# A change to a kernel

A Trainium2 kernel in raw Bass. Each change is traced through the code before it is run; then its result is given, and at the end why.

## The inputs

From the reference program:

~~~python
D_MODEL = 1024
BATCH = 1
SEQ = 1024
DEPTH = 1
DEC_BATCH = 8
DEC_SEQ = 16
PAST_LEN = 512
CHUNK = 64
MIX_W = D_MODEL // 2
N_BRANCH = 4
CONV_W = 4
EPS = 1e-6
S5_GROUP = 16
S5_GROUPS = MIX_W // S5_GROUP
S5_STATE = 64
GDN_HEADS = 4
GDN_DK = MIX_W // GDN_HEADS
GDN_DV = MIX_W // GDN_HEADS
LRU_BLOCKS = 8
LRU_BW = MIX_W // LRU_BLOCKS
LRU_C = 8.0
SSD_HEADS = 8
SSD_HEADDIM = MIX_W // SSD_HEADS
SSD_GROUPS = 2
SSD_STATE = 128
SSD_CONV_DIM = MIX_W + 2 * SSD_GROUPS * SSD_STATE
N_EXPERTS = 16
N_EXPERT_GROUPS = 4
EXPERTS_PER_GROUP = N_EXPERTS // N_EXPERT_GROUPS
TOP_K = 2
D_EXPERT = D_MODEL // 2
MOE_BLOCK = 128
IN_SPLITS = (MIX_W, 3 * MIX_W, MIX_W, GDN_HEADS, GDN_HEADS, MIX_W, MIX_W, MIX_W, SSD_CONV_DIM, SSD_HEADS, N_BRANCH * D_MODEL)
IN_COLS = sum(IN_SPLITS)
kernel_name = 'hybrid_streaming_encoder_step'
~~~

The reference program's inputs, by name, type and shape:

~~~text
x_prompt: float32 [1, 1024, 1024]
x_sample: float32 [8, 16, 1024]
c_prompt: float32 [1, 1024]
c_sample: float32 [8, 1024]
state_s5_re: float32 [1, 8, 32, 64]
state_s5_im: float32 [1, 8, 32, 64]
state_gdn: float32 [1, 8, 4, 128, 128]
cache_gdn_conv: float32 [1, 8, 3, 1536]
state_lru: float32 [1, 8, 512]
cache_lru_conv: float32 [1, 8, 3, 512]
state_ssd: float32 [1, 8, 8, 64, 128]
cache_ssd_conv: float32 [1, 8, 3, 1024]
norm_mix_w: float32 [1, 1024]
norm_moe_w: float32 [1, 1024]
norm_final_w: float32 [1024]
w_ada: float32 [1, 1024, 6144]
b_ada: float32 [1, 6144]
w_in: float32 [1, 1024, 9232]
s5_a_re: float32 [1, 32, 64]
s5_a_im: float32 [1, 32, 64]
s5_b_re: float32 [1, 32, 64, 16]
s5_b_im: float32 [1, 32, 64, 16]
s5_c_re: float32 [1, 32, 16, 64]
s5_c_im: float32 [1, 32, 16, 64]
s5_log_dt: float32 [1, 32]
s5_d: float32 [1, 512]
s5_w_glu: float32 [1, 512, 512]
gdn_conv_w: float32 [1, 4, 1536]
gdn_a_log: float32 [1, 4]
gdn_dt_bias: float32 [1, 4]
gdn_norm_w: float32 [1, 128]
lru_conv_w: float32 [1, 4, 512]
lru_conv_b: float32 [1, 512]
lru_w_a: float32 [1, 8, 64, 64]
lru_b_a: float32 [1, 512]
lru_w_x: float32 [1, 8, 64, 64]
lru_b_x: float32 [1, 512]
lru_lambda: float32 [1, 512]
ssd_conv_w: float32 [1, 4, 1024]
ssd_conv_b: float32 [1, 1024]
ssd_a_log: float32 [1, 8]
ssd_dt_bias: float32 [1, 8]
ssd_d: float32 [1, 8]
ssd_norm_w: float32 [1, 512]
w_branch: float32 [1, 4, 512, 1024]
w_out: float32 [1, 1024, 1024]
router_w: float32 [1024, 16]
router_bias: float32 [16]
moe_w_gate: float32 [1, 16, 1024, 512]
moe_w_up: float32 [1, 16, 1024, 512]
moe_w_down: float32 [1, 16, 512, 1024]
~~~

## The kernel

This version passes the check below. Parts that the changes do not touch are left out, as marked.

~~~python
import itertools
from contextlib import ExitStack
import numpy as np
import concourse.bass as bass
from concourse import mybir
F32 = mybir.dt.float32
ALU = mybir.AluOpType
ACT = mybir.ActivationFunctionType
AX = mybir.AxisListType
P = 128
D = 1024
KD = D // P
NP_TOK, NSEQ, SLEN = 1024, 8, 16
T = NP_TOK + NSEQ * SLEN
N3 = T // 3
NT = T // P
MIX = D // 2
KM = MIX // P
GH, SH = 4, 8
NE = 16
BLK = 32
NGB = ((2 * T + NE * (BLK - 1)) // BLK + 3) // 4
NST = 2 * NGB
NB = 2 * NST
# ... lines 25 to 33 left out
def _cst(name, n):
    CST[name] = (sum(v[1] for v in CST.values()), n)
_cst("ident", P); _cst("ones", P); _cst("eps", 1)
# ... lines 37 to 40 left out
NCST = sum(v[1] for v in CST.values())
VEC = {}
def _vec(name, n):
    VEC[name] = (sum(v[1] for v in VEC.values()), n)
# ... lines 45 to 49 left out
NVEC = sum(v[1] for v in VEC.values())
# ... lines 51 to 53 left out
def plan_tiles():
# ... lines 55 to 62 left out
    count, at = [0, 0], {}
    for name, m, s in names:
        at[(name, m)] = (s, count[s])
        count[s] += 1
    return at
# ... lines 68 to 84 left out
BLOCK_FORMS = [0, 0, 1, 1, 2, 1, 2, 1]
def block_counts():
# ... lines 87 to 92 left out
    for j in range(1, 5):
        n += 1
        count[("sum", 0, j)] = n
    for b, (e, p, h) in enumerate(BLOCKS):
        for j in (1, 2) if b % 2 == 0 else (3, 4):
            if b // 2 + 1 < len(BLOCKS) // 2:
                n += 1
                count[("sum", b // 2 + 1, j)] = n
        if e < 3:
            done = sum(BLOCK_FORMS[:b % 8])
            for i in range(done, done + BLOCK_FORMS[b % 8]):
# ... lines 104 to 117 left out
HALF = {x: (i, sum(j == i for _, j in HALF_LOADS[:n + 1])) for n, (x, i) in enumerate(HALF_LOADS)}
assert len(HALF) == len(HALF_LOADS)
def visits_after():
    after, slots = {}, {}
    for n, (a, p, hs) in enumerate(VISITS):
        slot = HALF[(a, p, hs[0])][0]
        if slot in slots and n > LOOP_UNITS + 2 and a != "gc":
            after.setdefault(UNIT[slots[slot]], []).append(n)
        slots[slot] = (a, p, hs[-1])
# ... lines 127 to 133 left out
ROUTE_MASK, ROUTE_NBLK, ROUTE_POS, ROUTE_E0, ROUTE_OJ, ROUTE_IDS, ROUTE_IDX, ROUTE_TAB, ROUTE_DST = range(1, 10)
# ... lines 135 to 149 left out
STAGE0 = [sum(len(s) for s in STEPS[:c]) for c in range(NT)]
STEP0 = [[sum(sum(s) for s in STEPS[:c]) + sum(STEPS[c][:st]) for st in range(len(STEPS[c]))] for c in range(NT)]
# ... lines 152 to 154 left out
        last = c == NT - 1
# ... lines 156 to 177 left out
        last = c == NT - 1
# ... lines 179 to 201 left out
def build(nc, A):
    with ExitStack() as ctx:
        def sb(name, shape):
            return ctx.enter_context(nc.sbuf_tensor(name, shape, F32))
        def sem(name):
            return ctx.enter_context(nc.semaphore(name))
# ... lines 208 to 211 left out
        cond = sb("cond", [P, 72])
# ... lines 213 to 224 left out
        arena = sb("arena", [P, ARENA])
# ... lines 226 to 230 left out
        AW = [cut(at, 4096) for at in (0, 4096, 17408, 31232)]
# ... lines 232 to 238 left out
        def bank(b, n=512, w=1):
            return psum[:, 512 * b:512 * b + n]
# ... lines 241 to 244 left out
        def c_(name, a=0, n=None):
            o, w = CST[name]
            return cst[:, o + a:o + a + (w if n is None else n)]
        def v_(name, a=0, n=1):
            return vec[:, VEC[name][0] + a:VEC[name][0] + a + n]
        ident, ones = c_("ident"), c_("ones")
# ... lines 251 to 277 left out
        k_act = sem("k_act"); k_dve = sem("k_dve"); l_a = sem("l_a"); l_m = sem("l_m"); l_done = sem("l_done")
        a_wb = sem("a_wb")
        a_wt = sem("a_wt"); a_wc = sem("a_wc"); a_uc = sem("a_uc"); a_v = sem("a_v"); a_ve = sem("a_ve")
        a_ca = sem("a_ca"); a_k = sem("a_k"); a_dd = sem("a_dd"); a_s = sem("a_s"); a_y = sem("a_y")
        a_g = sem("a_g"); a_gs = sem("a_gs"); a_fin = sem("a_fin")
        m_r = sem("m_r"); m_sc = sem("m_sc");
        u_sums = sem("u_sums"); u_fill = sem("u_fill"); u_ev = sem("u_ev"); u_add = sem("u_add")
        u_st = [sem("u_st%d" % i) for i in range(3)]
        y_st = sem("y_st"); y_in = sem("y_in")
# ... lines 287 to 295 stand in the diff
        class Steps:
            def __init__(self, eng, own):
                self.eng, self.own, self.n = eng, own, {}
            def tell(self, ins, s):
                ins.then_inc(s, 1)
                self.n[s.name] = self.n.get(s.name, 0) + 1
            def then(self, ins, s=None):
                s = self.own if s is None else s
# ... lines 304 to 324 left out
        def load_pair(sp, a, i, h=0):
            slot = HALF[(a, i, h)][0]
            sp.dma_start(WH[slot], A[a][i // 2][:, 2048 * (i % 2):2048 * (i % 2 + 1)]).then_inc(s_slot[slot], 16)
# ... lines 328 to 330 left out
        def wait_pair(eng, a, i, h=0):
            slot, n = HALF[(a, i, h)]
            eng.wait_ge(s_slot[slot], 16 * (n + 1))
            return WH[slot]
# ... lines 335 to 360 left out
        fold = cond[:, 0:9]
# ... lines 362 to 389 left out
        STATE = QKV[:, 8:12, 0:NP_TOK].rearrange("p j (b h v) -> p j b h v", b=2, h=GH)
# ... lines 391 to 399 left out
        sCA = [cut(at, CAW).rearrange("p (w q l c) -> p w q l c", w=2, q=4, c=32) for at in (Rs, 17408)]
        sUC = [cut(at, T).rearrange("p (q h n) -> p q h n", q=4, h=2) for at in (Rs + CAW, 17408 + CAW)]
# ... lines 402 to 435 left out
        WSET = 31232
        wset = [cut(0, 12288), cut(WSET, 12288)]
        xg = [cut(12288, D), cut(13312, D)]
        xT = [cut(14336, D), cut(15360, D)]
        esg, ehid, ehT = cut(16384, 256), cut(16896, 256), cut(17408, 256)
# ... lines 441 to 452 left out
        gsig = [cut(at, 2 * NH).rearrange("p (m t) -> p m t", m=2) for at in (28928, 30080, 26624, 27776)]
        gsum = [cut(25472, 2 * NH).rearrange("p (m t) -> p m t", m=2), rows[:, 0:2 * NH].rearrange("p (m t) -> p m t", m=2)]
        bP0, bE1, bE2 = [late_partial[0], s5c[:, 0:NQ4]], late_partial[1], late_partial[2]
        block_forms = [[[cut(at + 576 * (3 * h + j), 576).rearrange("p (k t) -> p k t", k=2) for j in range(3)] for h in range(2)]
                       for at in (31232, 22016, 31232, 12800)]
# ... lines 458 to 461 left out
        YM = {k: cut(at, KM * T).rearrange("p (k t) -> p k t", k=KM) for k, at in Y_AT.items()}
# ... lines 463 to 481 left out
        n_sq, used = GH + NT, GH - 1
        for name, m, terms in (("gdn_ss", 0, 0), ("ssd_ss", 0, KM)):
            root_no[(name, m)] = len(root_no)
            sq_no[(name, m)] = list(range(n_sq, n_sq + terms))
            for i in range(terms):
                if i < terms - 1:
                    used += 1
                    sq_reader[n_sq + i] = (s_sq_used, used)
# ... lines 490 to 493 left out
        def pe_tile(pe, name, m, w, src, K):
# ... lines 495 to 497 left out
            for n in range(3):
                if n == 2:
                    yield
# ... lines 501 to 521 left out
        def ada_cols(b, at, stage):
            for m in range(4):
                last = nc.tensor.matmul(bank(b)[:, at + 9 * m:at + 9 * (m + 1)], stage[:, P * m:P * (m + 1)], fold,
# ... lines 525 to 544 left out
        def dve_conv(V, n, d, dst, wname, wt, ntile, bias=None):
# ... lines 546 to 549 left out
            for k in range(4):
                a, b, w = d[:, k:k + NP_TOK], cb_seq(d)[:, :, k:k + SLEN], v_(wname, k * ntile + wt)
                if k == 0 and bias is None:
                    nc.vector.tensor_scalar(dst[:, 0:NP_TOK], a, w, None, ALU.mult)
                    V.then(nc.vector.tensor_scalar(ds, b, w, None, ALU.mult))
                elif k == 0:
# ... lines 556 to 573 left out
        def pe_blocks(pe):
            def product(b, i, w, x):
                if b == 0 and i in (2, 5):
                    freed(pe, "glu", 2 + (i == 5))
                elif i == 0 and b > 1:
                    pe.wait_ge(b_sum, 7 * (b - 1))
                elif i == 1:
                    pe.wait_ge(u_ev, 7 * len(UNITS) + b)
                elif i and b:
# ... lines 583 to 586 left out
            for b, (e, p, h) in enumerate(BLOCKS):
# ... lines 588 to 598 left out
                def ready(s, j):
                    if s:
                        pe.wait_ge(u_sums, BLOCK_COUNT[("sum", b // 2, s)])
# ... lines 602 to 604 left out
                ready(2, 2)
                product(b, 1, s2, t2)
                ready(3, 3)
                product(b, 2, s3, lo[:, :, right(h)])
                ready(1, 1)
                product(b, 3, s1, t1)
                product(b, 4, w0[:, 2:4], hi[:, :, left(h)])
                ready(0, 4)
                product(b, 5, w1[:, 2:4], t4)
                ready(4, 0)
# ... lines 615 to 669 left out
        def pe_units(pe, u0, u1):
            def product(i, w, x):
                if i >= 2:
                    pe.wait_ge(u_ev, i - 1)
                for k in range(4):
# ... lines 675 to 677 left out
                    yield
            for u in range(u0, u1):
# ... lines 680 to 687 left out
                yield from product(i, w[:, 0, 0:4], lo[:, :, left(h)])
                yield from product(i + 1, w[:, 0, 4:8], hi[:, :, left(h)])
# ... lines 690 to 695 left out
                yield from product(i + 2, s2, t2)
                yield from product(i + 3, s1, t1)
# ... lines 698 to 701 left out
                yield from product(i + 4, s3, lo[:, :, right(h)])
                if FIRST[u]:
                    pe.wait_ge(u_sums, sums_no(n, 4))
                yield from product(i + 5, s4, hi[:, :, right(h)])
                if new:
                    pe.wait_ge(u_sums, FORMS[(4, h)])
                yield from product(i + 6, w[:, 1, 4:8], t4)
# ... lines 709 to 723 left out
        def act_products(act, i0, i1):
            for i in range(i0, i1):
                u, j = i // 7, i % 7
                a, p, h = UNITS[u]
                if j == 0 and h == 0:
# ... lines 729 to 734 left out
                    if a == "xbc":
                        if p >= 2:
                            act.wait_ge(s_conv, 12 + 2 * (p - 1))
                        elif p == 0:
                            act.wait_ge(s_pstate, 16)
                        first = 12 + 2 * p
                    if a == "xc":
                        act.wait_ge(s_sq_used if p else d_gated, GH - 1 + KM - 1 if p else KM + 1)
                        first = 20 + 2 * p
# ... lines 744 to 748 left out
                if j == 0 and h == 0 and a in ("xbc", "xc"):
                    for e in range(2):
                        d = cb_s[2 * (p % 2) + e] if a == "xbc" else cb_l[2 * p + e]
                        nc.scalar.activation(cb_seq(d)[:, :, 0:3],
                                             hist[:, 24 * (first + e):24 * (first + e + 1)].rearrange("p (b t) -> p b t", t=3), ACT.Copy)
# ... lines 754 to 806 left out
        def store_block(act, j):
            act.wait_ge(e_yd, j + 1)
            act.dma_start(y_rows[j * P:(j + 1) * P, :], yb[j % 2]).then_inc(e_st[j % 2], 16)
        @block.sync
        def _(sp):
            sp.dma_start(cond[:, :], A["cT"]).then_inc(s_const, 16)
            sp.dma_start(cst[:, 0:CST_FIRST], A["cst"][:, 0:CST_FIRST]).then_inc(s_const, 16)
            sp.dma_start(vec[:, :], A["vec"]).then_inc(s_const, 16)
            for i in range(4):
                sp.dma_start(X[:, 2 * i:2 * i + 2, :], A["xT"][:, 2 * i:2 * i + 2, :]).then_inc(s_x[i], 16)
# ... lines 817 to 926 left out
                    load_pair(sp, ("br2", "br0", "out", "out")[e], 3 - i if e == 3 else i)
            sp.wait_ge(s_phase, 3 * 4)
            for i, (t0, w) in enumerate(SLICES):
                sp.dma_start(X[:, :, t0:t0 + w], A["xT"][:, :, t0:t0 + w]).then_inc(s_x[i], 16)
            for name, t in (("hist_out", hist_out), ("s5_out", s5_out), ("lru_out", lru_out)):
                sp.dma_start(A[name], t[:, :]).then_inc(s_out, 16)
            for c, t0 in enumerate(CHUNK_AT):
                sp.wait_ge(m_htok, 2 * c + 2)
# ... lines 935 to 941 stand in the diff
            sp.wait_ge(m_htok, 2 * NT + 1)
            sp.dma_start(gate_rows, gate_t).then_inc(m_grow, 16)
            sp.wait_ge(m_route, ROUTE_E0)
            def part_expert(j, i):
                e = sp.value_load(eint[:, 0, NST * i + j:NST * i + j + 1], min_val=0, max_val=NE - 1)
# ... lines 947 to 996 stand in the diff
                sp.dma_start(A["yT"][:, :, c * P:(c + 1) * P], hd(yg[s][1], 8)).then_inc(s_out, 16)
            sp.wait_ge(s_out, 16 * (3 + NT))
        @block.tensor
        def _(pe):
            pe.wait_ge(s_const, 16 * 3)
            pe.wait_ge(o_acc, KD)
            for c in range(NT):
                last = nc.tensor.matmul(bank(0)[:, c:c + 1], acc_a[:, P * c:P * (c + 1)], ones[:, 0:1], start=True, stop=True)
# ... lines 1005 to 1014 left out
            for n in range(3):
                for j in range(3):
                    c = 3 * n + j
                    last = nc.tensor.matmul(bank(3 + n)[:, P * j:P * (j + 1)], rs_a[:, c:c + 1].to_broadcast([P, P]), ident,
# ... lines 1019 to 1066 left out
            def spread(dst, r, t0):
                g = slice(r // 32 * 32, r // 32 * 32 + 32)
                return nc.tensor.matmul(dst, ident[g, r:r + 1].to_broadcast([32, P]), rows[g, t0:t0 + P], start=True, stop=True)
# ... lines 1070 to 1076 left out
            for c in range(NT):
# ... lines 1078 to 1091 left out
                nc.tensor.transpose(bank(2)[:, 0:96], rows[0:96, t0:t0 + P], ident[0:96, 0:96]).then_inc(c_bc, 1)
# ... lines 1093 to 1097 left out
                for h in range(GH):
                    nc.tensor.transpose(bank(5)[:, hs[h]], ck(4 + h), ident)
# ... lines 1100 to 1103 left out
                for h in range(GH):
                    last = nc.tensor.transpose(bank(2)[:, hs[h]], ck(8 + h), ident)
# ... lines 1106 to 1122 left out
                for lv, steps in enumerate(STEPS[c], 1):
                    n, at = STAGE0[c] + lv - 1, STEP0[c][lv - 1]
                    if lv == SOLVE:
                        pe.wait_ge(c_xt, 2 * (n + 1) + 3 * c)
                        for f in range(2):
                            pe.wait_ge(c_x, 2 * at - 1 + f)
# ... lines 1129 to 1139 left out
                        for i in range(steps):
                            if i:
                                pe.wait_ge(c_x, 2 * (at + i))
# ... lines 1143 to 1151 left out
                    for f in range(2):
                        if lv > 1:
                            pe.wait_ge(c_x, 2 * at - 1 + f)
                        for e in range(2):
                            last = nc.tensor.transpose(bank(3 + f)[:, hs[e]], gXT[2 * f + e], ident)
# ... lines 1157 to 1167 left out
                    for i in range(steps):
                        for f in range(2):
                            if i:
                                pe.wait_ge(c_x, 2 * (at + i) - 1 + f)
# ... lines 1172 to 1178 left out
                        if lv == SOLVE - 1 and not sample and i == 0:
                            pe.wait_ge(c_lk, n + 2)
                            for f in range(2):
                                for e in range(2):
                                    last = nc.tensor.transpose(bank(3 + f)[:, hs[e]], cLK[SOLVE % 2][:, hs[2 * f + e]], ident)
# ... lines 1184 to 1216 left out
                else:
                    for a in hs:
                        nc.tensor.matmul(bank(5)[:, a], cPS[:, a], ident, start=True, stop=False)
# ... lines 1220 to 1245 left out
            def spread_roots(f):
# ... lines 1247 to 1249 left out
                for i in range(3):
                    h, n = root_place(f, i)
                    g = slice(32 * h, 32 * h + 32)
                    last = nc.tensor.matmul(pset(s)[:, i, :], ident[g, 32 * h:32 * h + 1].to_broadcast([32, P]),
# ... lines 1254 to 1272 left out
            for c in range(NT):
# ... lines 1274 to 1282 left out
                nc.tensor.transpose(bank(3)[:, 256:336], rows[0:80, t0:t0 + P], ident[0:80, 0:80])
                for g in range(2):
                    nc.tensor.matmul(bank(3)[:, g * P:(g + 1) * P], xk(4 + g), xk(6 + g), start=True, stop=True)
                for g in range(2):
                    nc.tensor.transpose(bank(4)[:, g * P:(g + 1) * P], xk(4 + g), ident)
                for m in range(KM):
                    last = nc.tensor.transpose(bank(5)[:, m * P:(m + 1) * P], xk(m), ident)
# ... lines 1290 to 1305 left out
                for h in range(SH):
# ... lines 1307 to 1312 left out
                    else:
                        last = nc.tensor.matmul(y, dTMP[:, 64 * h:64 * h + 64], ident, start=False, stop=True)
# ... lines 1315 to 1362 left out
            for i in range(4):
# ... lines 1364 to 1366 left out
                for k in range(16):
                    last = nc.tensor.transpose(psum[:, 1024 + k * P:1024 + (k + 1) * P], wb[:, k * P:(k + 1) * P], ident)
# ... lines 1369 to 1448 left out
            def slice_scores(i):
                pe.wait_ge(o_lgc, i + 1)
                n, at = ((112, 128), (112, 0), (16, 256))[i]
                nc.tensor.transpose(bank(7)[:, at:at + n], olg[0:n, 0:P], ident[0:n, 0:n]).then_inc(m_r, 1)
            def half_rows(i, h):
# ... lines 1454 to 1457 left out
                for k in range(4):
                    last = nc.tensor.transpose(bank(5 + u % 2)[:, P * k:P * (k + 1)], HT[:, 4 * (h % 2) + k, t0:t0 + P], ident)
                last.then_inc(m_ht, 1)
# ... lines 1461 to 1489 left out
            nc.tensor.transpose(bank(5)[0:72, 0:P], mod_g, ident).then_inc(m_turn, 1)
            def x_rows(v0, v1):
                for v in range(v0, v1):
                    c, u = v // 2, 2 * NT + 1 + v
                    pe.wait_ge(m_htok, u - 1)
                    for k in range(4):
                        last = nc.tensor.transpose(bank(5 + u % 2)[:, P * k:P * (k + 1)],
                                                   X[:, 4 * (v % 2) + k, c * P:(c + 1) * P], ident)
                    last.then_inc(m_ht, 1)
            pe.wait_ge(m_route, ROUTE_MASK)
            for c in range(NT):
                last = nc.tensor.transpose(psum[0:16, P * c:P * (c + 1)], picked[:, 16 * c:16 * c + 16], ident)
            last.then_inc(m_turn, 1)
            x_rows(0, 7)
            pe.wait_ge(m_route, ROUTE_NBLK)
            nc.tensor.matmul(bank(7)[0:16, 200:201], c_("before")[0:16], ecol[:, 1:2], start=True, stop=True).then_inc(m_turn, 1)
            pe.wait_ge(m_route, ROUTE_POS)
            for c in range(NT):
                nc.tensor.transpose(bank(7)[:, 16 * c:16 * c + 16], cum_row[0:16, c * P:(c + 1) * P], ident[0:16, 0:16])
# ... lines 1509 to 1511 left out
            pe.wait_ge(m_route, ROUTE_OJ)
# ... lines 1513 to 1519 left out
            pe.wait_ge(m_route, ROUTE_IDS)
            nc.tensor.matmul(bank(4)[:, P:P + NGB], ids[0:96 + NGB], fold_j[0:96 + NGB], start=True, stop=True).then_inc(m_turn, 1)
            x_rows(15, 18)
            def turn_block(j):
                pe.wait_ge(e_x[j % 2], 16 * (j // 2 + 1))
                if j:
                    pe.wait_ge(e_xc, j)
                for k in range(KD):
# ... lines 1528 to 1571 stand in the diff
                    pe.wait_ge(f_e, s - 3)
                    pe.wait_ge(f_w, s - 3)
                for k in range(KD):
                    last = nc.tensor.matmul(bank(2 * (s % 4) + k // 4)[:, P * (k % 4):P * (k % 4 + 1)],
                                            yg[s][0][:, k * P:(k + 1) * P], fdg[s % 2], start=True, stop=True)
                last.then_inc(f_t, 1)
        @block.scalar
        def _(act):
            S = Steps(act, s_act)
            act.wait_ge(s_const, 16 * 3)
            act.wait_ge(s_zero, 1)
            nc.scalar.activation(condp.rearrange("p (k s) -> p k s", k=KD)[:, :, 0:9],
                                 cond[:, :].rearrange("p (k s) -> p k s", k=KD), ACT.Silu).then_inc(s_cond, 1)
# ... lines 1585 to 1601 left out
            at = 0
            def take(n):
                nonlocal at
                act_products(act, at, at + n)
                at += n
            act.wait_ge(s_rest, 16 * 4)
            for m in range(13):
# ... lines 1609 to 1612 left out
                if m:
                    act.wait_ge(s_conv, m)
                    S.then(nc.scalar.activation(QKV[:, m - 1, :], QKV[:, m - 1, :], ACT.Silu))
# ... lines 1616 to 1639 left out
            def evict(c, tag):
                take(max(GDN_COUNT[(c, tag)] // 4 - (tag in LAGGED) - at, 0))
# ... lines 1642 to 1705 left out
            def act_silu(m):
                act.wait_ge(s_conv, 12 + m + 1)
                nc.scalar.activation(XBC[:, m, :], XBC[:, m, :], ACT.Silu)
            def act_silu_y(a, m):
                act.wait_ge(u_add, 7 * (UNIT[(a, m // 2, 1)] + 1))
                return nc.scalar.activation(Y[:, m, :], Y[:, m, :], ACT.Silu)
            take(7 * LOOP_UNITS + 7 - at)
# ... lines 1713 to 1731 left out
            def act_mid(key):
                take(mid0 + MID_COUNT[key] // 4 - at)
# ... lines 1734 to 1766 left out
            take(7 * LRU_UNITS[0] - at)
            act.wait_ge(s_conv, 24)
            for pair in range(2):
# ... lines 1770 to 1794 left out
                take(7 * LRU_UNITS[pair + 1] - at)
            def act_chunks(i):
# ... lines 1797 to 1802 left out
                for q in range(4):
                    for k in range(4):
# ... lines 1805 to 1809 left out
                        if k % 2:
                            yield
            s50 = 7 * UNIT[("gate0", 0, 0)]
            def evict(i, tag):
                take(s50 + S5_COUNT[(i, tag)] // 4 - at)
            take(7 * UNIT[("ua", 1, 0)] + 2 - at)
            for _ in act_chunks(0):
                take(1)
            take(s50 - at)
            for i in range(4):
# ... lines 1820 to 1840 left out
                chunks = act_chunks(i + 1) if i < 3 else iter(())
# ... lines 1842 to 1875 left out
            def act_squares(i, m0, m1):
                for m in range(m0, m1):
# ... lines 1878 to 1883 left out
                    else:
                        if m >= 3:
                            act.wait_ge(o_acc, KD + q - 1)
                        elif i:
# ... lines 1888 to 1910 left out
            def act_half(i, h):
                u = HALF0[i] + h
                c = u // 2
                act.wait_ge(m_ht, u + 1)
# ... lines 1915 to 1951 left out
            for h in range(2):
                act_half(2, h)
            act.wait_ge(m_turn, TURN_GATE)
            nc.scalar.activation(gate_t, bank(5)[0:72, 0:P], ACT.Copy).then_inc(m_htok, 1)
            for v in range(2 * NT):
                c, u = v // 2, 2 * NT + 1 + v
                act.wait_ge(m_ht, u)
                nc.scalar.activation(X[:, 4 * (v % 2):4 * (v % 2) + 4, c * P:(c + 1) * P], hd(bank(5 + u % 2), 4),
                                     ACT.Copy).then_inc(m_htok, 1)
# ... lines 1961 to 1970 stand in the diff
                    act.wait_ge(f_y[2 + s % 2], 16 * (s // 2))
                for i in range(1 if j == NST - 1 else 2):
                    for h in range(2):
                        last = nc.scalar.activation(yr[s % 2][64 * i + 32 * b:64 * i + 32 * b + 32, 512 * h:512 * (h + 1)],
# ... lines 1975 to 1992 stand in the diff
                if 1 <= s < NT + 1:
                    i = s - 1
                    act.wait_ge(o_rs, UP_RS + i + 1)
                    if i >= 2:
                        act.wait_ge(f_t, i - 1)
                    nc.scalar.activation(fdg[i % 2], ident, ACT.Identity, scale=frs[:, i:i + 1]).then_inc(f_d, 1)
                if s >= 2:
                    i = s - 2
# ... lines 2001 to 2012 left out
        def _(pool):
# ... lines 2014 to 2016 left out
            def forms(h, dst):
                t1, t2, t4 = dst
                F.then(add(t1, lo[:, :, right(h)], lo[:, :, left(h)], ALU.subtract))
                yield
                F.then(add(t2, hi[:, :, right(h)], t1, ALU.subtract))
                yield
                F.then(add(t4, hi[:, :, left(h)], t2, ALU.subtract))
                yield
            def form_in_place(h):
                F.then(add(lo[:, :, right(h)], hi[:, :, right(h)], lo[:, :, right(h)], ALU.subtract))
            def sums(n):
# ... lines 2028 to 2031 left out
                yield
                F.then(add(s2, s1, w[:, 0, 0:4], ALU.subtract))
                yield
                F.then(add(s3, w[:, 0, 0:4], w[:, 1, 0:4], ALU.subtract))
                yield
                F.then(add(s4, w[:, 0, 4:8], s2, ALU.subtract))
                yield
# ... lines 2039 to 2056 left out
            for u in range(len(UNITS)):
# ... lines 2058 to 2064 left out
                then = itertools.repeat(0)
                if u == LOOP_UNITS:
                    then = forms(1, tforms[1])
                elif LAST[u] and u + 1 < len(UNITS):
# ... lines 2069 to 2094 left out
            def block_form(e, h, j):
# ... lines 2096 to 2099 left out
                elif j == 2:
                    F.then(add(t2, hi[:, :, right(h)], t1, ALU.subtract))
                elif j == 4:
# ... lines 2103 to 2105 left out
            def block_sum(n, j):
# ... lines 2107 to 2110 left out
                elif j == 2:
                    F.then(add(s2, s1, w0[:, 0:2], ALU.subtract))
                elif j == 3:
# ... lines 2114 to 2126 left out
            for b, (e, p, h) in enumerate(BLOCKS):
# ... lines 2128 to 2134 left out
                if e < 3 and BLOCK_FORMS[b % 8]:
                    if e < 2:
                        pool.wait_ge(y_in, 16 * (e + 2))
                    done = sum(BLOCK_FORMS[:b % 8])
                    for i in range(done, done + BLOCK_FORMS[b % 8]):
# ... lines 2140 to 2146 left out
            pool.wait_ge(m_route, ROUTE_IDX)
            def sample_rows(s):
                pool.wait_ge(e_ya, 2 * (s + 1) + (s == NGB - 1))
# ... lines 2150 to 2152 left out
            for j in range(NGB):
                if j >= 2:
                    pool.wait_ge(e_xt, j - 1)
                if j == 2:
                    pool.wait_ge(m_route, ROUTE_DST)
                if j >= 4:
                    sample_rows(j - 4)
                pool.indirect_dma_start(out=xg[j % 2], out_offset=None, in_=h_rows, in_offset=bass.IndirectOffsetOnAxis(
                    ap=idxi[:, j:j + 1], axis=0)).then_inc(e_x[j % 2], 16)
# ... lines 2162 to 2176 left out
        def _(dve):
# ... lines 2178 to 2182 left out
            V.then(tt(fold, ident[:, 0:9], ident[:, 32:41], ALU.add))
            V.then(tt(fold, fold, ident[:, 64:73], ALU.add))
            V.then(tt(fold, fold, ident[:, 96:105], ALU.add))
# ... lines 2186 to 2269 left out
            for c in range(NT):
# ... lines 2271 to 2301 left out
                V.then(tt(XTALL, ident.unsqueeze(1).unsqueeze(1).to_broadcast([P, 2, 2, P]),
# ... lines 2303 to 2309 left out
                for lv, steps in enumerate(STEPS[c], 1):
                    if lv < len(STEPS[c]):
                        V.then(masked(lv + 1), c_lk)
                    if lv == SOLVE:
                        for f in range(2):
                            dve.wait_ge(c_p, 2 * (STAGE0[c] + lv - 1) + 1 + f)
                            tt(hd(cPS[:, 256 * f:256 * (f + 1)], 2), by(ident, 2), hd(bank(5 * f)[:, 0:256], 2),
# ... lines 2317 to 2338 left out
                else:
                    wait_load(dve, "gdn_state", 0)
                    dve.wait_ge(c_us, c + 1)
                    for h in range(GH):
                        V.then(tt(hd(cUM[:, 256 * (h % 2):256 * (h % 2 + 1)], 2), by(cU[:, h * P:(h + 1) * P], 2), over(half, P),
                                  ALU.mult), c_um)
                        old = STATE[:, :, :, h, :]
                        decay = cEG[:, h * P + SLEN - 1:(h + 1) * P:SLEN].rearrange("p (j b) -> p j b", b=2)
                        V.then(tt(old, old, decay.unsqueeze(3).to_broadcast([P, 4, 2, P]), ALU.mult))
                        dve.wait_ge(c_s, c + h + 2)
                        new = hd(psum[:, 0:2048], 4)[:, :, 256 * (h % 2):256 * (h % 2 + 1)].rearrange("p j (b v) -> p j b v", b=2)
                        V.then(tt(old, old, new, ALU.add), c_ss)
# ... lines 2351 to 2499 left out
            def dve_recurrence(m):
                a, b, r = l_aa[m % 2], l_i[m % 2], l_r[m % 2]
                first = slice(NP_TOK, T, SLEN)
                dve.wait_ge(l_a, m + 1 + 2 * (m // 2 + 1))
                V.then(tt(b, b, r, ALU.mult))
                V.then(tt(lruc[:, 16:24], a[:, first], v_("lru_h0", 8 * m, 8), ALU.mult))
                V.then(tt(b[:, first], b[:, first], lruc[:, 16:24], ALU.add))
                V.then(nc.vector.memset(a[:, first], 0.0))
# ... lines 2508 to 2511 left out
            for m in range(4):
                a, b, r = l_aa[m % 2], l_i[m % 2], l_r[m % 2]
                first = slice(NP_TOK, T, SLEN)
# ... lines 2515 to 2537 left out
            def dve_masks():
# ... lines 2539 to 2543 left out
                V.then(nc.vector.tensor_copy(hd(sID4, 4), by(ident[0:32, 0:32], 4)))
# ... lines 2545 to 2637 left out
            tt(fold_j, ident[:, 0:NGB], ident[:, 32:32 + NGB], ALU.add)
            V.then(tt(hist[:, 552:552 + NGB], ident[:, 64:64 + NGB], ident[:, 96:96 + NGB], ALU.add))
# ... lines 2640 to 2691 left out
            V.then(tt(hd(picked, 36), hd(picked, 36), over(grp[:, 36:72], 4), ALU.mult), m_route)
# ... lines 2693 to 2705 left out
            V.then(ts(ecol[:, 1:2], ecol[:, 0:1], ROUND, None, ALU.subtract), m_route)
# ... lines 2707 to 2710 left out
            V.then(ts(cmpB[0:16, 0:NB], c_("block", 0, NB)[0:16], ecol[:, 2:3], None, ALU.is_ge), m_route)
# ... lines 2712 to 2718 left out
            V.then(nc.vector.tensor_copy(eint[:, 0, :], erow[:, 0, :]), m_route)
# ... lines 2720 to 2731 left out
            V.then(tt(a4[:, 1], a4[:, 1], over(rtmp[:, 0:NT], NGB), ALU.mult), m_route)
# ... lines 2733 to 2740 left out
            V.then(nc.vector.tensor_copy(ids[0:96 + NGB], bank(4)[0:96 + NGB, 0:P]), m_route)
# ... lines 2742 to 2745 left out
            V.then(tt(idxi, dstf[:, 0, :], bank(4)[:, P:P + NGB], ALU.add), m_route)
            for k in range(2):
                V.then(ts(posf[:, NT * k + NC7:NT * k + NT], c_("token", 0, 1), float(P * k), None, ALU.add))
            V.then(nc.vector.tensor_copy(posi, posf), m_route)
            V.then(nc.vector.tensor_copy(dstf[:, 1, :], idxi))
            V.then(stt(out=dstf[:, 0, :], in0=dstf[:, 0, :], scalar=-float(P) / 2048.0, in1=dstf[:, 1, :], op0=ALU.mult, op1=ALU.add))
            V.then(ts(dstf[:, 1, :], dstf[:, 1, :], NP_TOK - 0.5, float(1 << 20), ALU.is_lt, ALU.mult))
            V.then(stt(out=dstf[:, 0, :], in0=dstf[:, 0, :], scalar=-float(NP_TOK), in1=dstf[:, 1, :], op0=ALU.add, op1=ALU.add))
            V.then(nc.vector.tensor_copy(dsti, dstf[:, 0, :]), m_route)
            def dve_down(j):
                if j == 0:
# ... lines 2757 to 2776 stand in the diff
            dve.wait_ge(m_grow, 16 * (2 + NSEQ))
            for s in range(NT + 2):
                if s < NT:
                    c = CHUNKS[s]
                    y0, y1 = yg[s]
                    xc = X[:, :, c * P:(c + 1) * P]
                    dve.wait_ge(f_y[s % 4], 32 * (s // 4 + 1) + (16 * (NGB // 2) if s % 4 >= 2 else 0))
                    if c < NT - 1:
                        V.then(stt(out=hd(y0, 8), in0=hd(y0, 8), scalar=w12[:, 0, c:c + 1], in1=xc, op0=ALU.mult, op1=ALU.add))
# ... lines 2786 to 2806 left out
def _constants():
# ... lines 2808 to 2812 left out
    put("ident", np.eye(P))
# ... lines 2814 to 2832 left out
def kernel(**inputs):
# ... lines 2834 to 2845 left out
    arr["xT"] = np.ascontiguousarray(np.concatenate([i["x_prompt"].reshape(NP_TOK, D), i["x_sample"].reshape(P, D)])
# ... lines 2847 to 2932 left out
~~~

## The check

Each version is built for the chip and then run in the instruction-level simulator with its race detector on. The run must end, and the outputs must be finite and agree with the reference within bounds. A version can fail by a data race, a semaphore race, a deadlock, NaN or inf, wrong values, a read of memory that it has not written, or a refusal by the build. The simulator fills memory that was never written with NaN and refuses most reads of bytes that still belong to an earlier tile.

## Change 1, to the kernel above

~~~diff
--- before.py
+++ after.py
@@ -287,9 +287,9 @@
         m_route = sem("m_route"); m_turn = sem("m_turn")
         m_ht = sem("m_ht"); m_htok = sem("m_htok"); m_hst = [sem("m_hst%d" % i) for i in range(2)];
         m_or = sem("m_or");
-        e_wg, e_wu, e_wd = [[sem("e_w%s%d" % (w, i)) for i in range(2)] for w in "gud"]; e_x = [sem("e_x%d" % i) for i in range(2)]
-        e_xt = sem("e_xt"); e_xc = sem("e_xc"); e_g = sem("e_g"); e_u = sem("e_u"); e_sg = sem("e_sg"); e_hid = sem("e_hid")
-        e_ht = sem("e_ht"); e_htc = sem("e_htc"); e_d = sem("e_d"); e_ya = sem("e_ya"); e_yd = sem("e_yd")
+        e_w = [[sem("e_w%d%d" % (s, q)) for q in range(2)] for s in range(3)]; e_x = [sem("e_x%d" % i) for i in range(2)]
+        e_xt = sem("e_xt"); e_xc = sem("e_xc"); e_p = [sem("e_p%d" % s) for s in range(3)]; e_sg = sem("e_sg"); e_hid = sem("e_hid")
+        e_ht = sem("e_ht"); e_htc = sem("e_htc"); e_ya = sem("e_ya"); e_yd = sem("e_yd")
         e_st = [sem("e_st%d" % i) for i in range(2)]
         f_y = [sem("f_y%d" % i) for i in range(4)]; f_f = sem("f_f"); f_t = sem("f_t"); f_d = sem("f_d")
         f_e = sem("f_e"); f_w = sem("f_w"); m_grow = sem("m_grow")
@@ -935,7 +935,7 @@
                 sp.dma_start(h_rows[t0:t0 + P, :], htok[c % 2]).then_inc(m_hst[c % 2], 16)
                 if c == 3:
                     sp.wait_ge(o_fill, 3 * KD)
-                    for at, done in ((0, e_wg), (4096, e_wu)):
+                    for at, done in ((0, e_w[0]), (4096, e_w[1])):
                         for q in range(2):
                             a = at + 2048 * q
                             sp.dma_start(wset[0][:, a:a + 2048], A["moe"][0][:, a:a + 2048]).then_inc(done[q], 16)
@@ -947,50 +947,55 @@
                 return A["moe"][bass.ds(e, 1)].rearrange("a p c -> (a p) c")
             first = [part_expert(0, i) for i in range(2)]
             e0 = sp.value_load(eint[:, 0, 0:1], min_val=0, max_val=NE - 1)
-            for at, done in ((0, e_wg), (4096, e_wu)):
+            for at, done in ((0, e_w[0]), (4096, e_w[1])):
+                for q in range(2):
+                    a = at + 2048 * q
+                    sp.wait_ge(done[q], 16)
+                    sp.dma_start(wset[0][:, a:a + 2048], first[0][:, a:a + 2048], cond=(e0 > 0)).then_inc(done[q], 16)
+            for at, done in ((0, e_w[1]), (4096, e_w[2])):
                 for q in range(2):
                     a = at + 2048 * q
                     sp.dma_start(wset[1][:, a:a + 2048], first[1][:, a:a + 2048]).then_inc(done[q], 16)
-            for at, done in ((0, e_wg), (4096, e_wu)):
-                for q in range(2):
-                    a = at + 2048 * q
-                    sp.wait_ge(done[q], 32)
-                    sp.dma_start(wset[0][:, a:a + 2048], first[0][:, a:a + 2048], cond=(e0 > 0)).then_inc(done[q], 16)
-            sp.wait_ge(m_ht, 2 * NT)
-            for q in range(2):
-                a = 8192 + 2048 * q
-                sp.dma_start(wset[0][:, a:a + 2048], first[0][:, a:a + 2048]).then_inc(e_wd[q], 16)
-            sp.wait_ge(m_route, ROUTE_IDX)
-            for q in range(2):
-                a = 8192 + 2048 * q
-                sp.dma_start(wset[1][:, a:a + 2048], first[1][:, a:a + 2048]).then_inc(e_wd[q], 16)
             sp.wait_ge(m_grow, 16)
             grow = gate_rows.rearrange("(s k) f -> s (k f)", s=9)
             sp.dma_start(gate_p, grow[0:1].to_broadcast([P, D])).then_inc(m_grow, 16)
             sp.wait_ge(m_route, ROUTE_TAB)
-            now = None
+            def part_load(i, at, q, expert, done, changed=None):
+                a = at + 2048 * q
+                if changed is None:
+                    sp.dma_start(wset[i][:, a:a + 2048], expert[:, a:a + 2048]).then_inc(done[q], 16)
+                else:
+                    sp.dma_start(wset[i][:, a:a + 2048], expert[:, a:a + 2048], cond=(changed > 0)).then_inc(done[q], 16)
+            old, now = None, (first, (None, None))
             for j in range(NST + 1):
                 then = None
                 if j + 1 < NST:
                     then = ([part_expert(j + 1, i) for i in range(2)],
                             [sp.value_load(eint[:, 1, NST * i + j + 1:NST * i + j + 2], min_val=0, max_val=1) for i in range(2)])
-                    for at, used, done in ((0, e_g, e_wg), (4096, e_u, e_wu)):
-                        for q in range(2):
-                            sp.wait_ge(used, 2 * j + q + 1)
-                            for i in range(2):
-                                a = at + 2048 * q
-                                sp.dma_start(wset[i][:, a:a + 2048], then[0][i][:, a:a + 2048], cond=(then[1][i] > 0)).then_inc(done[q], 16)
-                if 1 <= j < NST:
+                for q in range(2):
+                    sp.wait_ge(e_p[0], 2 * j + q + 1)
+                    if then:
+                        part_load(0, 0, q, then[0][0], e_w[0], then[1][0])
+                    if j == 0:
+                        part_load(1, 8192, q, now[0][1], e_w[0])
+                    elif j >= 2:
+                        part_load(1, 8192, q, old[0][1], e_w[0], old[1][1])
+                if then:
                     for q in range(2):
-                        sp.wait_ge(e_d, 2 * (j - 1) + q + 1)
-                        for i in range(2):
-                            a = 8192 + 2048 * q
-                            sp.dma_start(wset[i][:, a:a + 2048], now[0][i][:, a:a + 2048], cond=(now[1][i] > 0)).then_inc(e_wd[q], 16)
+                        sp.wait_ge(e_p[1], 2 * j + q + 1)
+                        part_load(0, 4096, q, then[0][0], e_w[1], then[1][0])
+                        part_load(1, 0, q, then[0][1], e_w[1], then[1][1])
+                if j < NST:
+                    for q in range(2):
+                        sp.wait_ge(e_p[2], 2 * j + q + 1)
+                        if then:
+                            part_load(1, 4096, q, then[0][1], e_w[2], then[1][1])
+                        part_load(0, 8192, q, now[0][0], e_w[2], now[1][0])
                 if j == 2:
                     sp.wait_ge(m_grow, 32)
                     for b in range(NSEQ):
                         sp.dma_start(gate_s[SLEN * b:SLEN * (b + 1)], grow[b + 1:b + 2].to_broadcast([SLEN, D])).then_inc(m_grow, 16)
-                now = then
+                old, now = now, then
             for s, c in enumerate(CHUNKS):
                 sp.wait_ge(f_e, s + 1)
                 sp.wait_ge(f_w, s + 1)
@@ -1528,44 +1533,61 @@
                     last = nc.tensor.transpose(bank(2 + k // 4)[:, P * (k % 4):P * (k % 4 + 1)],
                                                xg[j % 2][:, k * P:(k + 1) * P], ident)
                 last.then_inc(e_xt, 1)
-            def down_step(j):
-                pe.wait_ge(e_htc, j + 1)
-                if j >= 2:
-                    pe.wait_ge(e_ya, j - 1)
+            def rows_in(w, i, j, q):
+                x = xT[j // 2 % 2]
+                for k in range(4 * q, 4 * q + 4):
+                    for h in range(2):
+                        o, a = 64 * i + 32 * h, P * k + 64 * i + 32 * (j % 2)
+                        last = nc.tensor.matmul(bank(w)[o:o + 32, 0:256], x[:, a:a + 32],
+                                                wset[i][:, 4096 * w + 512 * k + 256 * h:4096 * w + 512 * k + 256 * (h + 1)],
+                                                start=(k == 0), stop=(k == KD - 1))
+                    yield last
+            def rows_out(i, j, q):
+                for k in (2 * q, 2 * q + 1):
+                    yield None
+                    for h in range(2):
+                        o, a = 64 * i + 32 * h, P * (k % 2) + 64 * i + 32 * (k // 2)
+                        last = nc.tensor.matmul(bank(6 + j % 2)[o:o + 32], ehT[:, a:a + 32],
+                                                wset[i][:, 8192 + 1024 * k + 512 * h:8192 + 1024 * k + 512 * (h + 1)],
+                                                start=(k == 0), stop=(k == 3))
+                    yield last
+            def slot_loads(s, j):
+                if s == 0:
+                    return 32 + sum(16 * (n + 1 < NST) + 16 * (n == 0 or 2 <= n <= NST) for n in range(j))
+                if s == 1:
+                    return 48 + 32 * j
+                return 16 + sum(16 * (n + 1 < NST) + 16 for n in range(j))
+            def slot(s, j, first, second):
                 for q in range(2):
-                    pe.wait_ge(e_wd[q], 32 * (j + 1))
-                    for k in (2 * q, 2 * q + 1):
-                        for i in range(2):
-                            for h in range(2):
-                                o, a = 64 * i + 32 * h, P * (k % 2) + 64 * i + 32 * (k // 2)
-                                last = nc.tensor.matmul(bank(6 + j % 2)[o:o + 32], ehT[:, a:a + 32],
-                                                        wset[i][:, 8192 + 1024 * k + 512 * h:8192 + 1024 * k + 512 * (h + 1)],
-                                                        start=(k == 0), stop=(k == 3))
-                    last.then_inc(e_d, 1)
+                    pe.wait_ge(e_w[s][q], slot_loads(s, j))
+                    last = None
+                    for a, b in itertools.zip_longest(first(q), second(q)):
+                        last = b or a or last
+                    last.then_inc(e_p[s], 1)
+            def none(q):
+                return iter(())
             turn_block(0)
-            for j in range(NST):
-                pe.wait_ge(e_xc, j // 2 + 1)
-                x = xT[j // 2 % 2]
-                for w, ready, s in ((0, e_wg, e_g), (1, e_wu, e_u)):
-                    for q in range(2):
-                        pe.wait_ge(ready[q], 32 * (j + 1) + 16)
-                        for k in range(4 * q, 4 * q + 4):
-                            for i in range(2):
-                                for h in range(2):
-                                    o, a = 64 * i + 32 * h, P * k + 64 * i + 32 * (j % 2)
-                                    last = nc.tensor.matmul(bank(w)[o:o + 32, 0:256], x[:, a:a + 32],
-                                                            wset[i][:, 4096 * w + 512 * k + 256 * h:4096 * w + 512 * k + 256 * (h + 1)],
-                                                            start=(k == 0), stop=(k == KD - 1))
-                        last.then_inc(s, 1)
+            for j in range(NST + 2):
+                if j < NST:
+                    pe.wait_ge(e_xc, j // 2 + 1)
+                    if j:
+                        pe.wait_ge(e_sg, j)
+                slot(0, j, (lambda q: rows_in(0, 0, j, q)) if j < NST else none, (lambda q: rows_out(1, j - 2, q)) if j >= 2 else none)
+                if 1 <= j <= NST:
+                    pe.wait_ge(e_hid, j)
+                    for k in range(2):
+                        last = nc.tensor.transpose(bank(4)[:, k * P:(k + 1) * P], ehid[:, k * P:(k + 1) * P], ident)
+                    last.then_inc(e_ht, 1)
+                if j < NST:
+                    slot(1, j, lambda q: rows_in(1, 0, j, q), lambda q: rows_in(0, 1, j, q))
                 if j % 2 and j + 1 < NST:
                     turn_block((j + 1) // 2)
-                if j:
-                    down_step(j - 1)
-                pe.wait_ge(e_hid, j + 1)
-                for k in range(2):
-                    last = nc.tensor.transpose(bank(4)[:, k * P:(k + 1) * P], ehid[:, k * P:(k + 1) * P], ident)
-                last.then_inc(e_ht, 1)
-            down_step(NST - 1)
+                if 1 <= j <= NST:
+                    pe.wait_ge(e_htc, j)
+                    if j >= 3:
+                        pe.wait_ge(e_ya, j - 2)
+                if j <= NST:
+                    slot(2, j, (lambda q: rows_out(0, j - 1, q)) if j else none, (lambda q: rows_in(1, 1, j, q)) if j < NST else none)
             for s in range(NT):
                 pe.wait_ge(f_d, s + 1)
                 if s >= 4:
@@ -1961,10 +1983,10 @@
             def act_turned(j):
                 act.wait_ge(e_xt, j + 1)
                 if j >= 2:
-                    act.wait_ge(e_u, 4 * (j - 1))
+                    act.wait_ge(e_p[2], 4 * (j - 1))
                 nc.scalar.activation(xT[j % 2], psum[:, 1024:2048], ACT.Copy).then_inc(e_xc, 1)
             def act_down(j):
-                act.wait_ge(e_d, 2 * (j + 1))
+                act.wait_ge(e_p[0], 2 * (j + 3))
                 s, b = j // 2, j % 2
                 if s >= 2:
                     act.wait_ge(e_st[s % 2], 16 * (s // 2))
@@ -1975,18 +1997,18 @@
                                                     bank(6 + b)[64 * i + 32 * h:64 * i + 32 * h + 32], ACT.Copy)
                 last.then_inc(e_ya, 1)
             act_turned(0)
-            for j in range(NST):
-                act.wait_ge(e_g, 2 * (j + 1))
-                if j:
-                    act.wait_ge(e_hid, j)
-                nc.scalar.activation(esg, bank(0)[:, 0:256], ACT.Silu).then_inc(e_sg, 1)
+            for j in range(NST + 2):
+                if j >= 2:
+                    act_down(j - 2)
+                if j < NST:
+                    act.wait_ge(e_p[1], 2 * (j + 1))
+                    if j:
+                        act.wait_ge(e_hid, j)
+                    nc.scalar.activation(esg, bank(0)[:, 0:256], ACT.Silu).then_inc(e_sg, 1)
                 if j % 2 and j + 1 < NST:
                     act_turned((j + 1) // 2)
-                if j >= 3 and j % 2:
-                    store_block(act, (j - 3) // 2)
-                if j:
-                    act_down(j - 1)
-            act_down(NST - 1)
+                if j >= 4 and j % 2 == 0:
+                    store_block(act, (j - 4) // 2)
             nc.scalar.activation(small[:, 352:353], c_("eps"), ACT.Sqrt)
             store_block(act, NGB - 1)
             for s in range(NT + 2):
@@ -2757,20 +2779,20 @@
                     dve.wait_ge(m_grow, 32)
                 if j == NGB - 1:
                     dve.wait_ge(e_ya, NST - 1)
-                    dve.wait_ge(e_d, 2 * NST)
+                    dve.wait_ge(e_p[0], 2 * (NST + 2))
                     for h in range(2):
                         last = nc.vector.tensor_copy(yr[j % 2][96:P, 512 * h:512 * (h + 1)], bank(7)[64 + 32 * h:96 + 32 * h])
                     last.then_inc(e_ya, 1)
                 dve.wait_ge(e_ya, 2 * (j + 1) + (j == NGB - 1))
                 tt(yb[j % 2], yr[j % 2], gate_p, ALU.mult).then_inc(e_yd, 1)
             for j in range(NST):
+                if j >= 3 and j % 2:
+                    dve_down((j - 3) // 2)
                 dve.wait_ge(e_sg, j + 1)
-                dve.wait_ge(e_u, 2 * (j + 1))
+                dve.wait_ge(e_p[2], 2 * (j + 1))
                 if j:
                     dve.wait_ge(e_ht, j)
                 tt(ehid, esg, bank(1)[:, 0:256], ALU.mult).then_inc(e_hid, 1)
-                if j and j % 2 == 0:
-                    dve_down(j // 2 - 1)
                 dve.wait_ge(e_ht, j + 1)
                 nc.vector.tensor_copy(ehT, bank(4)[:, 0:256]).then_inc(e_htc, 1)
             dve_down(NGB - 1)
~~~

### Trace

1. The diff, in order.
 - Semaphores: six e_wg/e_wu/e_wd plus e_g, e_u, e_d become six e_w[s][q] and three e_p[s].
 - SP preload at c == 3: same bytes of wset[0], now on e_w[0] and e_w[1].
 - SP loads: order, regions and guards change. The waits m_ht ≥ 2*NT and ROUTE_IDX go, and `old` is kept.
 - PE: three slots per step. Down work lags by 1 (expert 0) and by 2 (expert 1). Banks 0, 1, 4, 6, 7 are involved.
 - ACT: act_down and store_block move, and act_turned's e_u wait becomes e_p[2].
 - DVE: dve_down moves, and its last e_d wait becomes e_p[0].
 - Constants: NGB = (2800//32 + 3)//4 = 22, NST = 44.

2. Slot contents. Slot 0 is `rows_in(0, 0, j, q)` (wset[0] columns 0..4095) with `rows_out(1, j - 2, q)` (wset[1] from 8192). Slot 1 is wset[0] from 4096 and wset[1] from 0. Slot 2 is wset[1] from 4096 and wset[0] from 8192. For each q the columns are 512k with k in 4q..4q+3, or 1024k with k in 2q, 2q+1. Both give the 2048-wide piece at 2048q that `part_load` fills, so regions match semaphores.

3. Load counts before the loop. e_w[0][q] gets 16 + 16 = 32; e_w[1][q] gets 16 + 16 + 16 = 48; e_w[2][q] gets 16. `slot_loads` at j = 0 returns 32, 48, 16. SP's `wait_ge(done[q], 16)` comes while only the preload is outstanding on that semaphore, since the wset[1] loads are issued afterwards. Partial completions of two DMAs therefore cannot meet it.

4. Slot 0 counts in the loop. Trip 0 adds 32 (gate of step 1, down-1 of step 0), trip 1 adds 16, and trips 2 to 42 add 32. Trip 43 adds 16 (no `then`, old is step 42). Trip 44 adds 16 (old is step 43). The formula has `(n + 1 < NST)` plus `(n == 0 or 2 <= n <= NST)`, the same sequence. PE at 45 sums n = 0..44, exactly what has been issued. Each PE wait asks for the whole issued total, and SP's trip j waits e_p[0] ≥ 2j+q+1, which lies behind PE's wait for j. Sharing a semaphore between two DMAs is safe here by the Trainium skill's DMA page, which trusts only the full count.

5. Which expert is resident? At SP trip 2 `old` is step 1, loaded after slot(0,2), the reader of step 0. PE reads step 1 at slot(0,3). Generally step n-1 loads at trip n and is read at slot(0,n+1). Trip 44 has old = step 43, now = None, and `if j < NST` guards `now[0]`. Down-0 of step j loads after slot(2,j), which read step j-1, and is read in slot(2,j+1). The first down loads carry changed = None, hence are unconditional. No stale expert arises.

6. Slots 1 and 2: 48 + 32j matches two loads per trip 0..42. Slot 2 adds 32 for trips 0..42, then 16 at trip 43; the formula at j = 44 gives the same. SP waits e_p[1] only while `then` exists, and e_p[2] up to 2*43+2 = 88, which PE reaches at j = 43.

7. Does removing ROUTE_IDX and m_ht expose the down regions? SP still waits `m_route, ROUTE_TAB` (8, above ROUTE_IDX 7) before either. wset[0] from 8192 waits e_p[2] ≥ 1, signalled by PE long after its HT transposes. Matmuls finish in program order, as the Trainium skill's TensorE page says. The guards are stronger than the removed ones.

8. Which instruction carries e_p? In slot 0 the pairs are (a,None), (a,b), (a,None), (a,b). The final `b or a or last` is the second generator's last matmul, issued after the first's. In slot 2 the second generator is rows_in, also issued last. With `none` on either side the other's last is kept. Every slot has one non-None last per q.

9. Banks 0 and 1. Slot(0,j) starts bank 0 after e_sg ≥ j, so ACT has read step j-1. Slot(1,j) starts bank 1 after e_hid ≥ j, so DVE has read it. ACT reads bank 0 after e_p[1] ≥ 2(j+1), while PE in slot 2 uses bank 1 and 6/7. DVE reads bank 1 after e_p[2] ≥ 2(j+1), while PE goes to bank 0 and 6/7. The groups open together in one bank occupy separate 32-partition quadrants, so their start flags do not clear each other.

10. ehT lives longer now: could DVE overwrite it before slot(0,j) uses step j-2? DVE writes step j-1 after e_ht ≥ j, and that transpose is issued after slot(0,j). In-order completion covers it. Bank 4 is rewritten at PE trip j after e_htc ≥ j-1 in trip j-1. ehid and esg are held by e_ht and e_hid.

11. Banks 6 and 7. Step j occupies bank 6 + j%2 from slot(2,j+1) to slot(0,j+2). act_down(j) waits e_p[0] ≥ 2(j+3), the end of slot(0,j+2). The next user is slot(2,j+3), behind e_ya ≥ j+1. Meanwhile PE writes the other bank. At the end DVE waits e_p[0] ≥ 92, and PE makes 46*2 = 92. It reads quadrants 2 and 3 of bank 7 while ACT reads 0 and 1; different quadrants do not collide by the Trainium skill's PSUM page.

12. Deadlock over the lag. ACT trip 3 act_down(1) needs slot(0,3), which needs e_sg ≥ 3 from ACT trip 2. DVE at j = 3 waits e_ya ≥ 2 from that act_down, and PE's slots 0, 1 and 2 at trip 3 do not need DVE's step 3. ACT trip 4 store_block(0) needs e_yd ≥ 1, produced by DVE before its step 3. act_down(4), at ACT trip 6, needs store 0, issued at trip 4, and Pool's sample_rows(0), which needs only e_ya ≥ 2. At the end stores 0..20 fall on j = 4..44 and store 21 follows; dve_down 0..20 falls on odd 3..43. No cycle.

13. Buffers xT and yb. act_turned(jb) waits e_p[2] ≥ 4(jb-1): the old xT's last step is 2jb-3 and slot 2 is its last reader. yb[j%2] is rewritten after e_ya from an act_down that waited e_st for store j-2. Turn_block(jb) sits before slot(2,2jb-1), yet act_turned needs only slot(2,2jb-3), so it proceeds.

14. Late accesses. PE's part of the output phase starts behind f_d, after ACT's final store, which needs all of the down work. Pool's tail lines are left out; nothing printed ties them to removed semaphores. SP keeps a third generation of loaded values, and the printed lines show no register limit.

15. Weighing. Counts, regions, banks and lags agree on first, middle and last trips. The riskiest new access is slot(0,j) reading ehT and wset[1]'s down weights two steps late. It is closed by e_ht being issued after slot 0, and by SP's e_p[0] wait before the reload. The forecast is that the version passes, with register pressure on SP as the residue.

Verdict before the run: it passes the check (chance of passing: 84 in 100).

### Result

The version passed the check. It also gave the right result on a Trainium2 chip.

## Why change 1 passed

A near version failed with a data race:

~~~text
RaceCondition: Single-core race (core 0)
WRITE(arena) without proper synchronization with prior op READ(arena) which is PE instruction #5044, but this WRITE is only synchronized with PE instructions through #5043. The current op is SDMA packets on HWDGE queue of SP (qSPDynamicHW) engines 0,1,2,3,4,5,6,7,8,9,10,11,12,13,14,15 (#299 on engine 0).
Prior Instruction I-15198 :  PE Matmult out=[dt.float32@psum_set:[[4096, 32], [1, 256]]] in=[dt.float32@arena_set+1536:[[46080, 128], [1, 256]], dt.float32@arena_set+15776:[[46080, 128], [1, 32]]] start_tensor_calc=False stop_tensor_calc=False tile_size=(128, 32) tile_position=(0, 0) 
[cut]
~~~

From that version to this one:

~~~diff
--- before.py
+++ after.py
@@ -1545,4 +1545,5 @@
             def rows_out(i, j, q):
                 for k in (2 * q, 2 * q + 1):
+                    yield None
                     for h in range(2):
                         o, a = 64 * i + 32 * h, P * (k % 2) + 64 * i + 32 * (k // 2)
@@ -1550,5 +1551,4 @@
                                                 wset[i][:, 8192 + 1024 * k + 512 * h:8192 + 1024 * k + 512 * (h + 1)],
                                                 start=(k == 0), stop=(k == 3))
-                    yield last
                     yield last
             def slot_loads(s, j):
@@ -1561,6 +1561,7 @@
                 for q in range(2):
                     pe.wait_ge(e_w[s][q], slot_loads(s, j))
+                    last = None
                     for a, b in itertools.zip_longest(first(q), second(q)):
-                        last = b if b is not None else a
+                        last = b or a or last
                     last.then_inc(e_p[s], 1)
             def none(q):
~~~

The easiest place to break is which matmul carries `e_p[s]`. SP reloads weights after `sp.wait_ge(e_p[0], 2 * j + q + 1)`, so the increment must sit on the last matmul issued in that half slot. `zip_longest` advances `first` and then `second`. `rows_out` does `yield None`, then issues its matmuls, then `yield last`. Its final matmul therefore follows `rows_in`'s final k, and `last = b or a or last` picks it. PE matmuls finish in program order (the Trainium skill's TensorE page), so it covers all the earlier reads.

The near version issued `rows_out`'s matmuls at the first yield and returned the same `last` again at the second. In slot 0 the fourth pair held `rows_in`'s new matmuls as a and that older one as b, and b was chosen.

The message fits. `arena_set+1536` is 512*3, so k = 3 and h = 0 of `wset[0]`. 15776 is 15360 + 384 + 32, so `xT[1]` with k = 3 and odd j. The output starts at partition 0. This is `rows_in(0, 0, j, 0)`. It is PE #5044, while the SP write waited only through #5043, likely `rows_out`'s last matmul. The write is likely `part_load(0, 0, q, ...)`. The rule comes from the code and the message.

The trace in hindsight. The forecast was right. Step 8 decided it: in slot 0 the pairs are (a,None), (a,b), (a,None), (a,b), and the last b is issued after the last a. That is the property the near version lost. Step 15 ranks the late reads of ehT and the down weights as riskiest and credits SP's e_p[0] wait; that wait is only as good as the carrier found in step 8. One clause of step 12 is too narrow: it says `sample_rows(0)` needs only e_ya ≥ 2, but Pool reaches it at its j = 4, behind `pool.wait_ge(e_xt, j - 1)` and the ROUTE_DST wait. `turn_block(2)` gives e_xt ≥ 3 at PE trip 3, before ACT trip 6 needs the rows, so its conclusion of no cycle stands. Recounted and holding: load counts of 32, 48 and 16 before the loop, slot 0's trip sequence, 46*2 = 92, stores 0 to 20 on even trips 4 to 44. Step 14 rested on left-out lines (Pool's tail, SP registers), and step 7's HT transposes partly so; the result settles the register doubt.

To carry over. When matmuls from two generators are interleaved and one of them carries the release of a buffer, list the issue order of the last round and check that the increment sits on the last matmul issued, not on a value yielded again from an earlier round.
